# A change to a kernel

A Trainium2 kernel in Tile. Each change is traced through the code before it is run; then its result is given, and at the end why.

## The inputs

From the reference program:

~~~python
D_MODEL = 1024
BATCH = 1
SEQ = 512
DEPTH = 1
D_MIX = D_MODEL
MLSTM_WIDTH = D_MIX // 2
MLSTM_HEADS = 4
MLSTM_HEAD_DIM = MLSTM_WIDTH // MLSTM_HEADS
MLSTM_CHUNK = 64
CONV_WIDTH = 4
POOL_WIDTH = D_MIX - MLSTM_WIDTH
POOL_WINDOWS = (2, 4, 8, 16)
POOL_GROUPS = len(POOL_WINDOWS)
POOL_GROUP_DIM = POOL_WIDTH // POOL_GROUPS
N_IN = 4 * MLSTM_WIDTH + 2 * MLSTM_HEADS + POOL_WIDTH
N_EXPERTS = 32
TOP_K = 4
D_FF = D_MODEL
SWIGLU_LIMIT = 7.0
SWIGLU_ALPHA = 1.702
EXPERT_BLOCK = 128
EPS = 1e-5
CHUNK = 64
N_HEADS_SB = 8
HEAD_DIM_SB = 64
D_SB = N_HEADS_SB * HEAD_DIM_SB
N_GROUPS_SGU = 8
GROUP_DIM_SGU = 64
D_SGU = N_GROUPS_SGU * GROUP_DIM_SGU
SGU_CHUNK = 128
Q_BLOCK = 128
EPS_2 = 1e-6
IN_WIDTHS = (D_SB, D_SB, D_SB, D_SB, D_SGU, D_SGU, D_SGU, D_MODEL, D_MODEL)
D_IN = 4 * D_SB + 3 * D_SGU + 2 * D_MODEL
_drawn_inputs = setup_inputs
def setup_inputs(seed=0):
    out = dict(first_inputs(seed))
    for name, value in second_inputs(seed + 1).items():
        if name != "x":
            out[name + "_2"] = value
    return out
def setup_inputs(seed=0):
    import zlib
    import numpy as np
    out = dict(_drawn_inputs(seed))
    spreads = {}
    factors = {'ig_b': 200.0,
     'b_gate': 8.0,
     'b_up': 8.0,
     'b_down': 8.0,
     'sgu_ln_g_2': 3.307,
     'sgu_ln_b_2': 3.27,
     'b_spatial_2': 2.928}
    for name, (base, spread) in spreads.items():
        noise = np.random.default_rng([zlib.crc32(name.encode()), seed]).standard_normal(out[name].shape)
        drawn = base * np.exp(spread * noise) if base else spread * noise
        out[name] = __import__('jax').numpy.asarray(drawn.astype(out[name].dtype))
    for name, factor in factors.items():
        out[name] = (out[name] * factor).astype(out[name].dtype)
    return out
~~~

## The kernel

This version passes the check below. Parts that the changes do not touch are left out, as marked.

~~~python
import math
from contextlib import ExitStack
import concourse.bass as bass
import concourse.tile as tile
from concourse import mybir
F32 = mybir.dt.float32
F32R = mybir.dt.float32r
BF = mybir.dt.bfloat16
I32 = mybir.dt.int32
U32 = mybir.dt.uint32
AF = mybir.ActivationFunctionType
OP = mybir.AluOpType
X = mybir.AxisListType.X
S, D, P = 512, 1024, 128
NTC = S // P
KD = D // P
H1 = 4
H2, DH2 = 8, 64
NE, TOPK = 32, 4
C = 112
DW, FW = 9, 11
NR = 2
DE, DE2 = 5, 4
IN_ORDER = {mybir.EngineType.DVE, mybir.EngineType.Activation, mybir.EngineType.SP}
LAG = 2
N8, N4 = 17, 14
FILL = [[(0, 2), (0, 3)], [(1, 0)], [(1, 1), (1, 2)], [(1, 3)], [(0, 0), (0, 1)]]
ALL = slice(None)
def f32(ap):
    return ap.bitcast(F32)
def sl(pair, *idx):
    return pair[0][idx], pair[1][idx]
def row(ap, n):
    return bass.AP(tensor=ap.tensor, offset=ap.offset, ap=[[0, P], [1, n]])
class K:
    def __init__(self, tc, ctx, a):
        self.tc, self.nc, self.a = tc, tc.nc, a
        nc = self.nc
        self.c = c = ctx.enter_context(tc.tile_pool(name="consts", bufs=1))
        self.w = ctx.enter_context(tc.tile_pool(name="work", bufs=1))
        self.ps = ctx.enter_context(tc.tile_pool(name="psum", bufs=1, space=bass.MemoryType.PSUM))
        dr = ctx.enter_context(tc.tile_pool(name="dram", bufs=1, space=bass.MemoryType.DRAM))
        self.h2d = dr.tile([S, D], F32, name="h2d")
        self.x1d = dr.tile([S + C, D], F32, name="x1d")
        self.y1d = dr.tile([S, D], F32, name="y1d")
        self.half = None
        self.fixed, self.ready = None, []
        self.specs, self.loaded, self.used, self.depth = [], [], 0, 2
        self.stop = math.inf
        jp = c.tile([P, P], I32, name="jp")
        nc.gpsimd.iota(jp, pattern=[[1, P]], base=0, channel_multiplier=-1)
        self.jp = jp
        self.ident = c.tile([P, P], F32, name="ident")
        nc.vector.tensor_scalar(self.ident, jp, 0.0, None, op0=OP.is_equal)
        self.neghalf, self.one, self.zero, self.eps = (c.tile([P, 1], F32, name=n) for n in ("neghalf", "one", "zero", "eps"))
        for t, v in ((self.neghalf, -0.5), (self.one, 1.0), (self.zero, 0.0), (self.eps, 1e-5)):
            nc.vector.memset(t, v)
        self.posm = c.tile([P, NTC, NE], F32, name="posm")
        self.entry = c.tile([P, NTC, NE, 5], BF, name="entry")
        self.most = c.tile([P, 1], F32, name="most")
    def b8(self, name, shape=(P, 4, S), dt=F32):
        if self.fixed:
            return self.fixed[name]
        return self.w.tile(list(shape), dt, name=name, tag="b8", bufs=N8)
    def b4(self, name, shape=(P, D), dt=F32):
        if self.fixed:
            return self.fixed[name]
        return self.w.tile(list(shape), dt, name=name, tag="b4", bufs=N4)
    def tmp(self, name, shape=(P, S), dt=F32):
        return self.b4(name, shape, dt)
    def bank2(self, name, shape=(P, 2, S)):
        if self.fixed:
            return self.fixed[name]
        return self.ps.tile(list(shape), F32, name=name, tag="A", bufs=3)
    def bank(self, name, shape=(P, S)):
        if self.fixed:
            t = self.fixed["bank"]
            return t if len(shape) == 2 else t.rearrange("p (a b) -> p a b", b=shape[2])
        return self.ps.tile(list(shape), F32, name=name, tag="B", bufs=2)
    def mm_bank(self):
        if self.half is None:
            self.half = self.bank2("mm")
            return self.half[:, 0]
        t, self.half = self.half[:, 1], None
        return t
    def small(self, name, shape, dt=F32, bufs=1):
        return self.c.tile(list(shape), dt, name=name, tag=name, bufs=bufs)
    def fetch(self, n):
        while len(self.loaded) < min(self.used + n, len(self.specs), self.stop):
            src = self.specs[len(self.loaded)]
            t = self.b8("wr", (P, 2048))
            n_ = src.shape[1] * src.shape[2]
            self.onsync = self.nc.sync.dma_start(t[:, :n_].rearrange("p (a b) -> p a b", a=src.shape[1]), src)
            self.loaded.append((t, n_))
    def split(self, t, n, later=None):
        hi, lo = self.b8("wh", (P, 2048), F32R), self.b8("wl", (P, 2048), F32R)
        self.nc.scalar.copy(hi[:, :n], t[:, :n])
        def low():
            self.nc.vector.tensor_tensor(lo[:, :n], t[:, :n], f32(hi[:, :n]), op=OP.subtract)
        if later is None:
            low()
        else:
            later.append(low)
        return hi, lo
    def next_w(self, later=None):
        if self.ready:
            self.fetch(self.depth)
            return self.ready.pop(0)
        self.fetch(1)
        t, n = self.loaded[self.used]
        self.loaded[self.used] = None
        r = self.split(t, n, later)
        self.used += 1
        self.fetch(self.depth)
        return r
    def wblock(self, ntile=2, ncol=512):
        out = []
        for _ in range(ntile):
            hi, lo = self.next_w()
            out += [(hi[:, o:o + ncol], lo[:, o:o + ncol]) for o in range(0, 2048, ncol)]
        return out
    def hilo(self, src, hi, lo):
        self.nc.scalar.copy(hi, src)
        return self.nc.vector.tensor_tensor(lo, src, f32(hi), op=OP.subtract)
    def mm3(self, ps, l, r, start, stop):
        mm = self.nc.tensor.matmul
        mm(ps, l[0], r[0], start=start, stop=False)
        mm(ps, l[1], r[0], start=False, stop=False)
        mm(ps, l[0], r[1], start=False, stop=stop)
    def rstd(self, ss, scale, eps, n=1):
        m, r = self.small("ms%d" % n, [P, n], bufs=2), self.small("rs%d" % n, [P, n], bufs=2)
        self.nc.gpsimd.tensor_scalar(m, ss, scale, eps, op0=OP.mult, op1=OP.add)
        e = self.neghalf if n == 1 else self.neghalf.to_broadcast([P, n])
        self.nc.gpsimd.tensor_tensor(r, m, e, op=OP.pow)
        return r
    def norm(self, h, x, junk, eps, g):
        ss = self.small("ss", [P, 1], bufs=4)
        sq = self.nc.scalar.activation(junk, x, AF.Square, accum_out=ss)
        return sq, self.nc.vector.scalar_tensor_tensor(h, x, self.rstd(ss, 1.0 / D, eps), g, op0=OP.mult, op1=OP.mult)
    def transposes(self, src, use):
        n = src.shape[0]
        for k0 in range(0, src.shape[1] // P, 4):
            pt = self.bank("tp", (P, 4, P))[:, :, :n]
            for i in range(4):
                self.nc.tensor.transpose(pt[:, i], src[:, (k0 + i) * P:(k0 + i + 1) * P], self.ident[:n, :n])
            use(k0, pt)
    def new_hT(self):
        self.hT = [(self.b8("hTh", dt=F32R), self.b8("hTl", dt=F32R)) for _ in range(2)]
    def hT_chunk(self, h, c):
        s = slice(c * P, (c + 1) * P)
        def use(k0, pt):
            self.ondve = self.hilo(pt, *sl(self.hT[k0 // 4], ALL, ALL, s))
        self.transposes(h, use)
    def hT_at(self, kk, s=ALL):
        return sl(self.hT[kk // 4], ALL, kk % 4, s)
    def proj_T(self, w, m):
        p = self.mm_bank()
        for kk in range(KD):
            self.mm3(p, sl(w[kk], ALL, slice(m * P, (m + 1) * P)), self.hT_at(kk), kk == 0, kk == KD - 1)
        return p
    def proj_N(self, w, c, order=range(KD), p=None):
        p = self.mm_bank() if p is None else p
        for i, kk in enumerate(order):
            self.mm3(p, self.hT_at(kk, slice(c * P, (c + 1) * P)), w[i], i == 0, i == KD - 1)
        return p
def weight_order(a):
    def cols(w, c0, n=512):
        kt = min(2048 // n, w.shape[0] // P)
        return [w[r:r + kt * P, c0:c0 + n].rearrange("(a p) c -> p a c", p=P) for r in range(0, w.shape[0], kt * P)]
    def rows(w):
        return [w[r:r + 2 * P].rearrange("(a p) c -> p a c", p=P) for r in range(0, D, 2 * P)]
# ... lines 172 to 189 left out
def front(k):
# ... lines 191 to 193 left out
    xt = [k.b4("xt%d" % c) for c in range(NTC)]
    g1, junk, v = k.b4("g1"), k.b4("junk"), k.b8("v", (P, NTC, H1, P + 1))
    nc.gpsimd.memset(v[:, :, :, P:], 1.0)
    k.new_hT()
    later, wv, ps = [], [], {}
    def weights():
        hi, lo = k.next_w(later)
        wv.extend((hi[:, o:o + S], lo[:, o:o + S]) for o in range(0, 2048, S))
    def product(c, i):
        if i == 0:
            ps[c] = k.mm_bank()
        for n, (l, r) in enumerate(((0, 0), (1, 0), (0, 1))):
            for kk in range(4 * i, 4 * i + 4):
                nc.tensor.matmul(ps[c], k.hT_at(kk, slice(c * P, (c + 1) * P))[l], wv[kk][r],
                                 start=(n == 0 and kk == 0), stop=(n == 2 and kk == KD - 1))
        if i == 1:
            nc.scalar.copy(v[:, c, :, :P], ps[c].rearrange("p (h d) -> p h d", h=H1))
    def normed(c):
        k.norm(xt[c], xt[c], junk, 1e-5, g1)
    with tc.manual_schedule(engines=IN_ORDER | {mybir.EngineType.PE}):
        nc.sync.dma_start(xt[0], x[0])
        nc.sync.dma_start(g1, row(a["norm1_g"], D))
        k.fetch(1)
        nc.sync.dma_start(xt[1], x[1])
        k.fetch(2)
        for c in (2, 3):
            nc.sync.dma_start(xt[c], x[c])
        normed(0)
        weights()
# ... lines 223 to 239 left out
        product(3, 1)
    k.depth = 4
    cw, psc, gb8 = k.small("cw", [P, 8, 4]), k.small("psc", [P, 4]), k.small("gb8", [8, 1])
    for t, n in ((gb8, "gate_b"), (cw, "conv_w"), (psc, "pool_scale")):
# ... lines 244 to 246 left out
    ins = nc.scalar.activation(gsb[:8], pg[:8], AF.Identity, bias=gb8)
# ... lines 248 to 261 left out
    nc.vector.tensor_tensor_scan(b, k.one.to_broadcast([P, S]), z, 0.0, op0=OP.mult, op1=OP.add)
# ... lines 263 to 265 left out
    ins = nc.scalar.activation(em, em, AF.Exp, scale=-1.0)
# ... lines 267 to 269 left out
    def conv(p, blk):
        raw, acc = k.tmp("craw"), k.tmp("cacc")
        nc.scalar.copy(raw, p)
        nc.vector.tensor_scalar(acc, raw, cw[:, blk, 3:4], None, op0=OP.mult)
        for j in (2, 1, 0):
            d = 3 - j
            nc.vector.scalar_tensor_tensor(acc[:, d:], raw[:, :S - d], cw[:, blk, j:j + 1], acc[:, d:], op0=OP.mult, op1=OP.add)
        return acc
    def silu(acc, scale, out):
        sg = k.tmp("csg")
        with tc.issue_after(ins.ins):
            last = nc.scalar.activation(sg, acc, AF.Sigmoid)
        nc.vector.scalar_tensor_tensor(out, acc, scale, sg, op0=OP.mult, op1=OP.mult)
        return last
# ... lines 284 to 303 left out
    def pool(g):
# ... lines 305 to 309 left out
        for lvl in range(g + 1):
            d = 1 << lvl
            dst = src if (g - lvl) % 2 == 0 else k.tmp("pp")
            nc.vector.tensor_tensor(dst[:, d:], cur[:, d:], cur[:, :S - d], op=OP.add)
            nc.gpsimd.tensor_copy(dst[:, :d], cur[:, :d])
# ... lines 315 to 320 left out
    def out_gate(c):
        if c == 0:
            k.fw = k.wblock()
        p = k.proj_N(k.fw, c)
        if c < 2:
            nc.scalar.copy(so[:, c], p)
        else:
            with tc.issue_after(last.ins):
                nc.scalar.activation(so[:, c], p, AF.Sigmoid)
    nm = k.b8("nm")
    rs = k.small("rr", [P, H1, NTC])
    with tc.issue_after(last.ins):
        pre = nc.scalar.preload_act_table_set("natural_log_exp_and_others")
    def maxima(h):
        mm = k.b4("Mbd", (P, 2, S))
        Mb, Md = mm[:, 0], mm[:, 1].rearrange("p (c t) -> p c t", t=P)
        i1 = nc.gpsimd.partition_broadcast(Mb, M[32 * h:32 * h + 1, :])
        return Mb, Md, i1, nc.vector.tensor_tensor(Md, Mb.rearrange("p (c t) -> p c t", t=P), later[:, None, :].to_broadcast([P, 4, P]), op=OP.add)
    def weights(h, mm):
        Mb, Md = mm
        Es = []
        for j in range(NTC):
# ... lines 343 to 345 left out
            E = t[:, o:o + n]
            o += n
            Es.append(E)
            with tc.issue_after(pre.ins):
                ins = nc.scalar.activation(E[:, :P], Md[:, j], AF.Exp, bias=Gc[:, j, h:h + 1], scale=-1.0)
                if n > P:
                    ins = nc.scalar.activation(E[:, P:], Mb[:, j * P + P:], AF.Exp, bias=Gc[:, j, h:h + 1], scale=-1.0)
        return Es, ins
    *mm, onpool, ondve = maxima(0)
    for f, i in FILL[H1]:
        (pool, out_gate)[f](i)
    Es, last = weights(0, mm)
    for h in range(H1):
        if h + 1 < H1:
            *mm, onpool, ondve = maxima(h + 1)
        pn = k.bank2("pn")
        pn = pn[:, :, :2 * (P + 1)].rearrange("p a (b w) -> p a b w", b=2)
        for j in range(NTC):
            n0 = j * P
            pS, E = k.bank("pS")[:, :S - n0], Es[j]
            nc.tensor.matmul(pS, kT[:, h, n0:n0 + P], qT[:, h, n0:], start=True, stop=True)
            nc.vector.tensor_tensor(E, pS, E, op=OP.mult)
            for c in range(j, NTC):
                nc.tensor.matmul(pn[:, c // 2, c % 2], E[:, (c - j) * P:(c - j + 1) * P], v[:, j, h],
                                 start=(j == 0 and c % 2 == 0), stop=(j == c), skip_group_check=True)
        if h + 1 < H1:
            Es, last = weights(h + 1, mm)
        R, mu, ss = (k.small(n_, [P, NTC], bufs=2) for n_ in ("R", "hmu", "hss"))
        R4, den = R.rearrange("p (a b) -> p a b", a=2), pn[:, :, :, P]
        nc.scalar.activation(R4, den, AF.Abs)
# ... lines 376 to 393 left out
    for g in range(4):
        p = k.mm_bank()
        nc.tensor.matmul(p, pw[:, g], pooled[:, g], start=True, stop=True)
        yp = k.tmp("yp")
        nc.scalar.activation(yp, p, AF.Copy, scale=psc[:, g:g + 1])
        k.hilo(yp, *k.hT_at(4 + g))
    with tc.issue_after(last.ins):
        nc.scalar.activation(so[:, :2], so[:, :2], AF.Sigmoid)
    for c in range(NTC):
# ... lines 403 to 407 left out
    x1 = [k.b4("x1%d" % c) for c in range(NTC)]
    g2, g2c, br, wr = k.b4("g2"), k.small("g2c", [P, KD]), k.small("br", [P, NE]), k.small("wrt", [P, KD, NE])
    with tc.issue_after(onpool.ins), tc.issue_after(ondve.ins):
        for c in range(NTC):
            nc.gpsimd.dma_start(x1[c], x[c])
        nc.gpsimd.dma_start(g2, row(a["norm2_g"], D))
        nc.gpsimd.dma_start(g2c, a["norm2_c"])
        nc.gpsimd.dma_start(wr, a["w_router"].rearrange("(k p) e -> p k e", p=P))
        nc.gpsimd.dma_start(br, row(a["b_router"], NE))
        nc.vector.tensor_tensor(wr, wr, g2c[:, :, None].to_broadcast([P, KD, NE]), op=OP.mult)
        biases(k)
    r = Routes(k)
    k.xgs = [k.b4("xg%d" % i) for i in range(2)]
    with tc.issue_after(onpool.ins):
        for t in k.xgs:
            nc.gpsimd.memset(t, 0.0)
        zero = nc.gpsimd.dma_start(k.x1d[S:], k.xgs[0][:C])
    k.depth = DW
    lg0, ss = r.lg, k.small("ssr", [P, NTC, 3])
    for i in range(2):
# ... lines 428 to 430 left out
        for c in range(NTC):
            nc.vector.tensor_tensor(x1[c][:, cols], k.proj_N(w, c, order), x1[c][:, cols], op=OP.add)
            y = k.b4("h2")
            nc.scalar.activation(y[:, cols], x1[c][:, cols], AF.Square, scale=D ** -0.5, accum_out=ss[:, c, i:i + 1])
            for o in range(i + 1 if i else 0):
                half = slice(512 * o, 512 * (o + 1))
                nc.vector.tensor_tensor(y[:, half], x1[c][:, half], g2[:, half], op=OP.mult)
            ht = k.tmp("ht", (P, 4, P))
            k.transposes(x1[c][:, cols], lambda _, pt: nc.scalar.copy(ht, pt))
            pl = k.bank("plg")
            for kk in range(4):
                nc.tensor.matmul(pl[:, :NE], ht[:, kk], wr[:, 4 * i + kk], start=(kk == 0), stop=(kk == 3))
            if i == 0:
                nc.vector.tensor_copy(lg0[:, c], pl[:, :NE])
                with tc.issue_after(zero.ins):
                    nc.gpsimd.tensor_scalar(ss[:, c, :1], ss[:, c, :1], 1e-5, None, op0=OP.add)
                continue
# ... lines 448 to 452 left out
            nc.vector.scalar_tensor_tensor(lg0[:, c], lg0[:, c], rs, br, op0=OP.mult, op1=OP.add)
            k.onact = nc.scalar.activation(y, y, AF.Copy, scale=rs)
            sent = nc.scalar.dma_start(k.h2d[c * P:(c + 1) * P, :], y)
            if c == NTC - 1:
                with tc.issue_after(sent.ins):
                    nc.scalar.dma_start(k.x1d[c * P:(c + 1) * P, :], x1[c])
            r.chunk(c, pl, rs)
    k.routes = r
def biases(k):
    nc, a = k.nc, k.a
# ... lines 463 to 477 left out
class Routes:
# ... lines 479 to 482 left out
        k.slots = k.small("slots", [P, C])
        nc.gpsimd.iota(io, pattern=[[1, P]], base=1, channel_multiplier=0)
        nc.vector.tensor_copy(k.slots, io[:, :C])
        self.tri, self.ones = k.small("tri", [P, P], BF), k.small("onesb", [P, P], BF)
        nc.vector.tensor_scalar(self.tri, k.jp, 0.0, None, op0=OP.is_gt)
        nc.vector.memset(self.ones, 1.0)
        pc, k.spare, k.row1 = k.small("pc", [P, 1], I32), k.small("pf", [P, 1]), k.small("row1", [P, 1])
        nc.gpsimd.iota(pc, pattern=[[1, 1]], base=1, channel_multiplier=1)
        nc.vector.tensor_copy(k.row1, pc)
        nc.vector.tensor_scalar(k.spare, pc, float(S - 1), None, op0=OP.add)
        for c in range(NTC):
            nc.vector.memset(k.entry[:, c, :, 1], float(c * P - S))
        self.lg, self.v8 = k.small("lg", [P, NTC, NE]), k.small("v8", [P, NTC, 8])
        self.mb = k.small("mb", [P, NTC, NE], BF)
        self.first = k.small("first", [P, NTC, 2, C], BF)
    def chunk(self, c, p, r):
        k, nc = self.k, self.k.nc
        lg, v8 = self.lg[:, c], self.v8[:, c]
        nc.vector.scalar_tensor_tensor(lg, p[:, :NE], r, lg, op0=OP.mult, op1=OP.add)
        nc.vector.max(v8, lg)
        nc.vector.memset(v8[:, TOPK:], 3e38)
        rest = k.small("rest", [P, NE], bufs=2)
        nc.vector.match_replace(rest, v8, lg, -3e38)
        nc.vector.tensor_tensor(self.mb[:, c], rest, lg, op=OP.not_equal)
        pp = k.bank("ppos")
        for cc in range(c + 1):
            nc.tensor.matmul(pp[:, :NE], self.tri if cc == c else self.ones, self.mb[:, cc], start=(cc == 0), stop=(cc == c))
        nc.vector.scalar_tensor_tensor(k.posm[:, c], pp[:, :NE], 1.0, self.mb[:, c], op0=OP.add, op1=OP.mult)
        for e in range(2):
            nc.vector.tensor_scalar(self.first[:, c, e], k.slots, k.posm[:, c, e:e + 1], None, op0=OP.is_equal)
            if e == 0:
                words(k, k.entry[:, c, :, 0], k.posm[:, c])
    def gates(self):
        k, nc = self.k, self.k.nc
        T = NTC
        gs, gd, rem = k.small("gs", [P, T]), k.small("gd", [P, T, NE]), k.small("rem", [P, T, NE])
        nc.vector.tensor_tensor(gd, self.lg, self.v8[:, :, 0:1].to_broadcast([P, T, NE]), op=OP.subtract)
        nc.scalar.activation(gd, gd, AF.Exp)
        nc.vector.tensor_tensor(gd, gd, self.mb, op=OP.mult)
        nc.vector.tensor_reduce(gs, gd, axis=X, op=OP.add)
        nc.vector.reciprocal(gs, gs)
        nc.vector.tensor_tensor(gd, gd, gs[:, :, None].to_broadcast([P, T, NE]), op=OP.mult)
        parts = [k.entry[:, :, :, i] for i in (2, 3, 4)]
        nc.vector.tensor_copy(parts[0], gd)
        nc.vector.tensor_tensor(rem, gd, parts[0], op=OP.subtract)
        nc.vector.tensor_copy(parts[1], rem)
        nc.vector.tensor_tensor(rem, rem, parts[1], op=OP.subtract)
        nc.vector.tensor_copy(parts[2], rem)
        pt = k.bank("ptot")
        for c in range(T):
            nc.tensor.matmul(pt[:, :NE], self.ones, self.mb[:, c], start=(c == 0), stop=(c == T - 1))
        nc.vector.tensor_reduce(k.most, pt[:, :NE], axis=X, op=OP.max)
def words(k, out, places):
    k.nc.vector.tensor_scalar(out, places, -1.0, k.row1, op0=OP.mult, op1=OP.add)
def rows_of(k, tok, ti, tf):
    placed = k.nc.vector.tensor_scalar(ti, tok, k.spare[:C], None, op0=OP.add)
    k.nc.vector.tensor_scalar(tf, tok, k.spare[:C], None, op0=OP.add)
    return placed
def at_slots(k, places):
    shp = [P, NTC, C]
    return k.slots[:, None, :].to_broadcast(shp), places[:, :, None].to_broadcast(shp)
def lists(k, places, entries, name):
    nc, n = k.nc, places.shape[2]
    pt = k.bank("pl")
    for e in range(n):
        if n == 1:
            oh = k.routes.first[:, :, 0]
        else:
            if e % 4 == 0:
                oh4 = k.b4("oh4", (P, 4, NTC, C), BF)
            oh = oh4[:, e % 4]
        nc.vector.tensor_tensor(oh, *at_slots(k, places[:, :, e]), op=OP.is_equal)
        for c in range(NTC):
            nc.tensor.matmul(pt[:C, 8 * e:8 * e + 5], oh[:, c], entries[:, c, e], start=(c == 0), stop=(c == NTC - 1))
    L = pt[:C, :8 * n].rearrange("p (e w) -> p e w", w=8)
    tok = k.small("tok" + name, [P, n], bufs=2)[:C]
    nc.vector.tensor_reduce(tok, L[:, :, :2], axis=X, op=OP.add)
    ti, tf, ga = (k.small(t + name, [P, n], dt, bufs=2)[:C] for t, dt in (("ti", I32), ("tf", F32), ("ga", F32)))
    rows_of(k, tok, ti, tf)
    nc.vector.tensor_reduce(ga, L[:, :, 2:5], axis=X, op=OP.add)
    return [(ti[:, e:e + 1], ga[:, e:e + 1], tf[:, e:e + 1]) for e in range(n)]
def first_rows(k):
    nc, pt = k.nc, k.bank("pl")
    for e in range(2):
        for c in range(NTC):
            for i in range(2):
                nc.tensor.matmul(pt[:C, e:e + 1], k.routes.first[:, c, e], k.entry[:, c, e, i:i + 1],
                                 start=(c + i == 0), stop=(c + i == NTC))
    ti, tf = k.small("ti2", [P, 2], I32)[:C], k.small("tf2", [P, 2])[:C]
    return ti, tf, rows_of(k, pt[:C, :2], ti, tf)
def first_gates(k):
    nc, pt = k.nc, k.bank("pl")
    for e in range(2):
        for c in range(NTC):
            nc.tensor.matmul(pt[:C, 4 * e:4 * e + 3], k.routes.first[:, c, e], k.entry[:, c, e, 2:], start=(c == 0), stop=(c == NTC - 1))
    ga = k.small("ga2", [P, 2])[:C]
    nc.vector.tensor_reduce(ga, pt[:C, :8].rearrange("p (e w) -> p e w", w=4)[:, :, :3], axis=X, op=OP.add)
    return ga
def moe(k):
    nc, tc, a = k.nc, k.tc, k.a
    xgs = k.xgs
    def gather(xg, rows):
        nc.gpsimd.indirect_dma_start(out=xg[:C], out_offset=None, in_=k.h2d,
                                     in_offset=bass.IndirectOffsetOnAxis(ap=rows, axis=0),
                                     bounds_check=S - 1, oob_is_err=False)
    def add_rows(y, rows):
        nc.gpsimd.indirect_dma_start(out=k.x1d, out_offset=bass.IndirectOffsetOnAxis(ap=rows, axis=0),
                                     in_=y[:C], in_offset=None, bounds_check=S + C - 1, oob_is_err=False, compute_op=OP.add)
    info = {}
    def listed(e0, n):
        es = slice(e0, e0 + n)
        info.update(zip(range(e0, e0 + n), lists(k, k.posm[:, :, es], k.entry[:, :, es], str(n))))
    ti, tf, placed = first_rows(k)
    for e in range(2):
        gather(xgs[e], ti[:, e:e + 1])
    k.fetch(FW)
    k.depth = 9
    bias, sel, self_ = k.bias, k.sel, k.self_
    def parts_T(src, name):
        hl = k.b4(name + "h", (P, KD, C), F32R), k.b4(name + "l", (P, KD, C), F32R)
        def use(k0, pt):
            k.ondve = k.hilo(pt, *sl(hl, ALL, slice(k0, k0 + 4)))
        k.transposes(src[:C], use)
        return hl
    def product(xT, b, one_of, get, steps=()):
        steps = iter(steps)
        p = k.bank2("pe")
        for i in range(2):
            nc.tensor.matmul(p[:C, i], one_of.to_broadcast([64, C]), b[:, i * 512:(i + 1) * 512], start=True, stop=False)
        hi, o = None, 0
        for kk in range(KD):
            if hi is None or o == hi.shape[1]:
                (hi, lo), o = get(), 0
            xh, xl = xT[0][:, kk], xT[1][:, kk]
            for n_, (l, r) in enumerate(((xh, hi), (xh, lo), (xl, hi))):
                for j in range(2):
                    nc.tensor.matmul(p[:C, j], l, r[:, o + j * 512:o + (j + 1) * 512], start=False, stop=(kk == KD - 1 and n_ == 2))
            o += D
            if o == hi.shape[1]:
                next(steps, None)
        return p[:C].rearrange("p a b -> p (a b)")
    lim = 7.0 / (1.0 + math.exp(-1.702 * 7.0))
    def gate(xT, one_of, get):
        p = product(xT, bias[0], one_of, get)
        sg = k.b4("sg")[:C]
        nc.scalar.activation(sg, p, AF.Sigmoid, scale=1.702)
        nc.vector.tensor_tensor(sg, p, sg, op=OP.mult)
        return sg
    def up(sg, xT, one_of, get):
        p = product(xT, bias[1], one_of, get)
        u = k.b4("u")[:C]
        nc.vector.tensor_scalar(u, p, 8.0, -6.0, op0=OP.min, op1=OP.max)
        nc.vector.scalar_tensor_tensor(u, sg, lim, u, op0=OP.min, op1=OP.mult)
        return u
    def down(aT, one_of, get, steps=()):
        return product(aT, bias[2], one_of, get, steps)
    def result(p, rows, g):
        y = k.b4("y")[:C]
        nc.scalar.activation(y, p, AF.Copy, scale=g)
        add_rows(y, rows)
    def longer_lists():
        trips = k.small("trips", [P, 1], I32)
        nc.vector.tensor_scalar(trips, k.most, float(C), float(NE), op0=OP.is_gt, op1=OP.mult)
        n = nc.values_load(trips[0:1, 0:1], min_val=0, max_val=NE)
        k4 = (P, KD, C)
        t = {"wr": k.b4("lwr"), "wh": k.b4("lwh", dt=F32R), "wl": k.b4("lwl", dt=F32R),
             "xh": k.b4("lxh", k4, F32R), "xl": k.b4("lxl", k4, F32R), "sg": k.b4("lsg"), "u": k.b4("lu")}
        for n_, i in t.items():
            nc.gpsimd.memset(i if n_ == "u" else f32(i[:, 0, :1]) if n_[0] == "x" else f32(i[:, :1]), 0.0)
        t["pe"], t["bank"] = k.bank2("lpe"), k.bank("lb")
        nc.vector.memset(t["pe"][:, 0, :1], 0.0)
        nc.vector.memset(t["bank"][:, :1], 0.0)
        t["ah"], t["al"], t["y"] = t["xh"], t["xl"], t["sg"]
        k.fixed = t
        with tc.For_i(0, n) as ev:
            one = bass.ds(ev, 1)
            pe, ae = k.small("pe", [P, NTC, 1]), k.small("ae", [P, NTC, 1, 5], BF)
            sf, sr = k.small("sf", [64, 1]), k.small("sr", [64, 1], F32R)
            nc.vector.tensor_copy(pe, k.posm[:, :, one])
            nc.vector.tensor_copy(ae, k.entry[:, :, one, :])
            nc.vector.tensor_copy(sf, self_[:, one])
            nc.vector.tensor_copy(sr, sf)
            ws = [a[w][one].rearrange("e r c -> (e r) c") for w in ("w_gate", "w_up", "w_down")]
            for r in range(1, -(-S // C)):
                pr = k.small("pr", [P, NTC, 1], bufs=2)
                nc.vector.tensor_scalar(pr, pe, -float(r * C), None, op0=OP.add)
                words(k, ae[:, :, :, 0], pr)
                (ti, ga, _), = lists(k, pr, ae, "x")
                gather(t["u"], ti)
                def stream():
                    for w in ws:
                        for r0 in range(0, D, P):
                            wr = k.b8("wr")
                            nc.sync.dma_start(wr, w[r0:r0 + P])
                            yield k.split(wr, D)
                it = stream()
                get = lambda: next(it)
                xT = parts_T(t["u"], "x")
                u = up(gate(xT, sr, get), xT, sr, get)
                result(down(parts_T(u, "a"), sr, get), ti, ga)
        k.fixed = None
    def weighted(p, g):
        y, yl = k.b4("yh", dt=F32R)[:C], k.b4("yl", dt=F32R)[:C]
        nc.scalar.activation(y, p, AF.Copy, scale=g)
        nc.vector.scalar_tensor_tensor(yl, p, g, f32(y), op0=OP.mult, op1=OP.subtract)
        return y, yl
    def next_aT(out):
        yield
        out.append(parts_T(u, "a"))
        yield
    with tc.issue_after(k.onact.ins), tc.issue_after(placed.ins):
        k.ready = [k.next_w() for _ in range(NR)]
        k.routes.gates()
        ga = first_gates(k)
    for i in range(2):
        info[i] = ti[:, i:i + 1], ga[:, i:i + 1], tf[:, i:i + 1]
    longer_lists()
    xT = parts_T(xgs[0], "x")
    for e in range(NE + 1):
        if e % 8 == 4 and e + 4 < NE:
            listed(e + 4, 8)
        if e < NE:
            one = sel[:, e:e + 1]
            sg = gate(xT, one, k.next_w)
        if e == 1:
            listed(2, 6)
            gather(xgs[0], info[2][0])
        if e == NE - 2:
            k.stop = k.used + 24
            places(k, [info[NE - 2][2], info[NE - 1][2]])
        if 0 < e < NE:
            aT = parts_T(u, "a")
        if e < NE:
            u = up(sg, xT, one, k.next_w)
        if e + 1 < NE:
            xT = parts_T(xgs[(e + 1) % 2], "x")
        if 0 < e < NE - 2:
            gather(xgs[e % 2], info[e + 2][0])
        if e:
            d = e - 1
            rows, g, tf = info[d]
            if d < NE - 2:
                result(down(aT, sel[:, d:d + 1], k.next_w), rows, g)
            elif d == NE - 2:
                k.depth = DE
                aT1 = []
                p = down(aT, sel[:, d:d + 1], k.next_w, next_aT(aT1))
            else:
                with tc.manual_schedule(engines=IN_ORDER):
                    before_last(k)
                    k.depth = DE2
                    k.ready = [k.next_w() for _ in range(4)]
                    ys = [weighted(p, info[d - 1][1])]
                    p = down(aT1[0], sel[:, d:d + 1], k.next_w)
                    k.wv = [k.next_w()]
                    ys.append(weighted(p, g))
                    later = []
                    k.wv.append(k.next_w(later))
                    next_norms(k, ys, later.pop())
def before_last(k):
    nc = k.nc
    k.xs = [k.b8("xs%d" % i, (P, 2, D)) for i in range(2)]
    k.gf, k.g2 = k.b4("gf"), k.b4("gg")
    def load(c):
        nc.sync.dma_start(k.xs[c // 2][:, c % 2], k.x1d[c * P:(c + 1) * P, :])
    k.stop += 2
    k.fetch(6)
    load(0)
    nc.sync.dma_start(k.gf, row(k.a["normf_g"], D))
    load(1)
    nc.sync.dma_start(k.g2, row(k.a["norm_g_2"], D))
    load(2)
    load(3)
    k.stop = math.inf
def places(k, tfs):
    nc = k.nc
    io, iof, k.ohs = k.tmp("io5", dt=I32), k.tmp("iof5"), k.b4("ohT", (P, 2, S), F32R)
    nc.gpsimd.iota(io, pattern=[[1, S]], base=0, channel_multiplier=0)
    nc.vector.tensor_copy(iof, io)
    for n, tf in enumerate(tfs):
        nc.vector.tensor_scalar(k.ohs[:C, n], iof[:C], tf, None, op0=OP.is_equal)
def next_norms(k, ys, low):
    nc = k.nc
    k.new_hT()
    hs, y1s, rs = {}, {}, {}
    def squares(c):
        p, x = k.bank2("pc"), k.xs[c // 2][:, c % 2]
        h, y1 = hs[c], y1s[c] = k.b4("h"), k.b4("y1")
        for i in range(2):
            parts = [(0, ys[0][0]), (0, ys[0][1]), (1, ys[1][0]), (1, ys[1][1])]
            for m, (n, y) in enumerate(parts):
                nc.tensor.matmul(p[:, i], k.ohs[:C, n, c * P:(c + 1) * P], y[:, 512 * i:512 * (i + 1)], start=(m == 0), stop=(m == 3))
        nc.vector.tensor_tensor(x, p.rearrange("p a b -> p (a b)"), x, op=OP.add)
        st = k.small("st", [P, 2], bufs=2)
        nc.scalar.activation(h, x, AF.Square, accum_out=st[:, :1])
        nc.vector.tensor_tensor(y1, x, k.gf, op=OP.mult)
        nc.scalar.activation(h, y1, AF.Square, accum_out=st[:, 1:])
        m, r = k.small("st_m", [P, 2], bufs=2), k.small("st_r", [P, 2], bufs=2)
        nc.gpsimd.tensor_scalar(m[:, :1], st[:, :1], 1.0 / D, 1e-5, op0=OP.mult, op1=OP.add)
        nc.gpsimd.tensor_scalar(st[:, :1], m[:, :1], 1e-6, None, op0=OP.mult)
        nc.gpsimd.tensor_scalar(m[:, 1:], st[:, 1:], 1.0 / D, None, op0=OP.mult)
        nc.gpsimd.tensor_tensor(m[:, 1:], m[:, 1:], st[:, :1], op=OP.add)
        k.onpool = nc.gpsimd.tensor_tensor(r, m, k.neghalf.to_broadcast([P, 2]), op=OP.pow)
        rs[c] = r
    def normed(c):
        nc.vector.scalar_tensor_tensor(hs[c], y1s[c], rs[c][:, 1:], k.g2, op0=OP.mult, op1=OP.mult)
    def transposed(c):
        k.hT_chunk(hs[c], c)
        k.onact = nc.scalar.activation(y1s[c], y1s[c], AF.Copy, scale=rs[c][:, :1])
        nc.scalar.dma_start(k.y1d[c * P:(c + 1) * P, :], y1s[c])
    squares(0)
    low()
    normed(0)
    squares(1)
    transposed(0)
    for c in range(1, NTC):
        normed(c)
        if c + 1 < NTC:
            squares(c + 1)
        transposed(c)
def back(k):
    nc, tc, a = k.nc, k.tc, k.a
    v = k.b8("v")
    wv = [(hi[:, o:o + 512], lo[:, o:o + 512]) for hi, lo in k.wv for o in range(0, 2048, 512)]
    for c in range(NTC):
        nc.scalar.copy(v[:, c], k.proj_N(wv, c))
    k.depth = 4
    with tc.issue_after(k.ondve.ins), tc.issue_after(k.onact.ins):
        w = k.wblock()
    qT, kT = k.b8("qT"), k.b8("kT")
    for m in range(4):
        nc.scalar.activation(qT[:, m], k.proj_T(w, m), AF.Copy, scale=DH2 ** -0.5)
# ... lines 815 to 822 left out
    bs = k.small("bs", [P, 8])
    with tc.issue_after(k.onpool.ins), tc.issue_after(kc.ins):
        nc.gpsimd.dma_start(wsT, a["w_spatial"])
        nc.gpsimd.memset(wsT[64:, :, :64], 0.0)
        nc.gpsimd.dma_start(bs, a["b_spatial"])
        nc.gpsimd.dma_start(ln[:, 0], row(a["sgu_ln_g"], S))
        nc.gpsimd.dma_start(ln[:, 1], row(a["sgu_ln_b"], S))
    k.depth = 2
    av = k.b8("av")
    vn, u = k.b8("vn", (P, 8, NTC, 64)), k.b8("u")
    def spatial(h):
        if h % 4 == 0:
            k.sw = k.wblock()
        c = h % 4
        p = k.proj_N(k.sw, c, p=k.bank("ps"))
        if h < 4:
            nc.scalar.copy(vn[:, :, c, :], p.rearrange("p (g d) -> p g d", g=8))
        else:
            nc.scalar.copy(u[:, c], p)
    with tc.issue_after(kc.ins):
        pre = nc.scalar.preload_act_table_set("natural_log_exp_and_others")
    units = []
# ... lines 845 to 852 left out
    def weights(unit):
        n = D if len(unit) == 3 else S
        z, e = k.bank2("z")[:, :, :n // 2], k.b4("e", (P, n))
        e2 = e.rearrange("p (a b) -> p a b", a=2)
        for h, c, o in unit:
            rows, blk, w = slice(DH2 * (h % 2), DH2 * (h % 2 + 1)), h // 2, (c + 1) * P
            zc, o = z[:, 2 * o // n], o % (n // 2)
            nc.tensor.matmul(zc[:, o:o + w], qT[rows, blk, c * P:w], kT[rows, blk, :w], start=(o == 0), stop=True, skip_group_check=True)
            nc.tensor.matmul(zc[:, o + c * P:o + w], idb, neg, start=False, stop=True, skip_group_check=True)
        nc.vector.tensor_scalar(e2, z, 40.0, None, op0=OP.min)
        nc.scalar.activation(e, e, AF.Exp)
# ... lines 864 to 868 left out
    def values(unit, z, e, pas):
        n = e.shape[1]
        for o in range(0, n, P):
            i = o % (n // 2)
            nc.tensor.transpose(z[:, 2 * o // n, i:i + P], e[:, o:o + P], k.ident)
        t = k.b4("wT", (P, n))
        nc.scalar.copy(t.rearrange("p (a b) -> p a b", a=2), z)
        for h, c, o in unit:
            pa = pas.get(h // 2)
            if pa is None:
                pa = pas[h // 2] = k.bank("pa", (P, NTC, P))
            for j in range(c + 1):
                nc.tensor.matmul(pa[:, c, DH2 * (h % 2):DH2 * (h % 2 + 1)], t[:, o + j * P:o + (j + 1) * P], v[:, j, h * DH2:(h + 1) * DH2],
                                 start=(h % 2 == 0 and c == 3 and j == 0), stop=(j == c), skip_group_check=True)
    todo, pas, k.half = [], {}, None
    with tc.issue_after(pre.ins):
        for i in range(len(units) + LAG):
            if i < len(units):
                *ze, last = weights(units[i])
                todo.append((units[i], *ze))
# ... lines 889 to 894 left out
            values(unit, z, e, pas)
            if len(unit) == 2:
                b = unit[0][0] // 2
                nc.scalar.copy(av[:, :, b * P:(b + 1) * P], pas[b])
    def gated_T(p, y, yT, c):
        s = k.tmp("sz")
        nc.scalar.activation(s, p, AF.Sigmoid)
        nc.vector.tensor_tensor(s, p, s, op=OP.mult)
        nc.vector.tensor_tensor(s, s, y, op=OP.mult)
        k.transposes(s, lambda _, pt: k.hilo(pt, *sl(yT, ALL, ALL, slice(c * P, (c + 1) * P))))
    def gelus(ins):
        with tc.issue_after(ins.ins):
            for c in range(NTC):
                nc.scalar.activation(vn[:, :, c, :], vn[:, :, c, :], AF.Gelu_apprx_tanh)
            ins = nc.scalar.activation(u, u, AF.Gelu_apprx_tanh)
        for c in range(NTC):
            group_norm(c)
        return ins
# ... lines 913 to 925 left out
    def branch(y, g, use, between=lambda ins: ins):
        ins = last
        for i in range(2):
            w = k.wblock()
            for m in range(4):
                p = k.proj_T(w, m)
                with tc.issue_after(ins.ins):
                    sg = nc.scalar.activation(g[i][:, m], p, AF.Sigmoid)
            if i == 0:
                ins = between(sg)
        for i in range(2):
            w = k.wblock(1)
            for m in range(4):
# ... lines 939 to 941 left out
                use(i, m, p)
    yaT = (k.b8("yaTh", dt=F32R), k.b8("yaTl", dt=F32R))
    w = k.wblock()
    with tc.issue_after(last.ins):
        for c in range(NTC):
            gated_T(k.proj_N(w, c), av[:, c], yaT, c)
    k.depth = 1
    ga = [k.b8("ga%d" % i) for i in range(2)]
    branch(yaT, ga, lambda i, m, p: nc.vector.tensor_tensor(ga[i][:, m], p, ga[i][:, m], op=OP.mult), gelus)
    for g in range(8):
        p = k.bank("pmix")
        nc.tensor.matmul(p[:, :256], wsT[:, g], vn[:, g].rearrange("p n d -> p (n d)"), start=True, stop=True)
        ug = u[:, :, g * 64:(g + 1) * 64]
        nc.vector.scalar_tensor_tensor(ug, p[:, :256].rearrange("p (n d) -> p n d", n=NTC), bs[:, g:g + 1], ug, op0=OP.add, op1=OP.mult)
    ybT = (k.b8("ybTh", dt=F32R), k.b8("ybTl", dt=F32R))
    w = k.wblock()
    for c in range(NTC):
        gated_T(k.proj_N(w, c), u[:, c], ybT, c)
    gb = [k.b8("gb%d" % i) for i in range(2)]
    def merge(i, m, p):
        if not (i or m):
            k.new_hT()
        nc.vector.tensor_tensor(gb[i][:, m], p, gb[i][:, m], op=OP.mult)
        nc.vector.tensor_tensor(gb[i][:, m], ga[i][:, m], gb[i][:, m], op=OP.add)
        k.hilo(gb[i][:, m], *k.hT_at(4 * i + m))
    branch(ybT, gb, merge)
# ... lines 968 to 974 left out
    def out(c):
        for i in range(2):
            cols = slice(512 * i, 512 * (i + 1))
            nc.vector.scalar_tensor_tensor(x3[c][:, cols], x3[c][:, cols], ms[:, c, 2:3], fg[:, cols], op0=OP.mult, op1=OP.mult)
            nc.sync.dma_start(a["out"][c * P:(c + 1) * P, cols], x3[c][:, cols])
# ... lines 980 to 994 left out
def whole(tc, a):
    with ExitStack() as ctx:
        k = K(tc, ctx, a)
        front(k)
        moe(k)
        back(k)
_OUT = (1, S, D)
def _laid_out(i):
    import numpy as np
    def cols(v):
        return v.reshape(-1, P).T
    one = {n: i[n][0] for n in ("x", "norm1_g", "w_in", "w_out", "pool_w", "norm2_g", "w_router", "b_router", "w_gate",
                                "b_gate", "w_up", "b_up", "w_down", "b_down")}
# ... lines 1008 to 1018 left out
def kernel(**inputs):
# ... lines 1020 to 1024 left out
    aps = {n: nc.dram_tensor("in_" + n, v.shape, mybir.dt.from_np(v.dtype), kind="ExternalInput").ap()
           for n, v in arrays.items()}
    out = nc.dram_tensor("out_0", _OUT, F32, kind="ExternalOutput").ap()
# ... lines 1028 to 1033 left out
~~~

## The check

Each version is built for the chip and then run in the instruction-level simulator with its race detector on. The run must end, and the outputs must be finite and agree with the reference within bounds. A version can fail by a data race, a semaphore race, a deadlock, NaN or inf, wrong values, a read of memory that it has not written, or a refusal by the build. The simulator fills memory that was never written with NaN and refuses most reads of bytes that still belong to an earlier tile. Tile gives a tile its slot at its first write; tiles of one tag take their slots in the order in which the code first writes them, while other ready work may be reordered; a deadlock over slots is found when the kernel is built.

## Change 1, to the kernel above

~~~diff
--- before.py
+++ after.py
@@ -18,7 +18,7 @@
 H2, DH2 = 8, 64
 NE, TOPK = 32, 4
 C = 112
-DW, FW = 9, 11
+DW, FW = 10, 11
 NR = 2
 DE, DE2 = 5, 4
 IN_ORDER = {mybir.EngineType.DVE, mybir.EngineType.Activation, mybir.EngineType.SP}
@@ -527,11 +527,12 @@
         nc.vector.tensor_tensor(rem, gd, parts[0], op=OP.subtract)
         nc.vector.tensor_copy(parts[1], rem)
         nc.vector.tensor_tensor(rem, rem, parts[1], op=OP.subtract)
-        nc.vector.tensor_copy(parts[2], rem)
+        ins = nc.vector.tensor_copy(parts[2], rem)
         pt = k.bank("ptot")
         for c in range(T):
             nc.tensor.matmul(pt[:, :NE], self.ones, self.mb[:, c], start=(c == 0), stop=(c == T - 1))
         nc.vector.tensor_reduce(k.most, pt[:, :NE], axis=X, op=OP.max)
+        return ins
 def words(k, out, places):
     k.nc.vector.tensor_scalar(out, places, -1.0, k.row1, op0=OP.mult, op1=OP.add)
 def rows_of(k, tok, ti, tf):
@@ -595,8 +596,7 @@
     ti, tf, placed = first_rows(k)
     for e in range(2):
         gather(xgs[e], ti[:, e:e + 1])
-    k.fetch(FW)
-    k.depth = 9
+    k.depth, k.stop = 9, len(k.loaded)
     bias, sel, self_ = k.bias, k.sel, k.self_
     def parts_T(src, name):
         hl = k.b4(name + "h", (P, KD, C), F32R), k.b4(name + "l", (P, KD, C), F32R)
@@ -690,13 +690,16 @@
         yield
         out.append(parts_T(u, "a"))
         yield
-    with tc.issue_after(k.onact.ins), tc.issue_after(placed.ins):
+    with tc.issue_after(placed.ins):
+        gd = k.routes.gates()
+        ga = first_gates(k)
+    with tc.issue_after(k.onact.ins), tc.issue_after(gd.ins):
         k.ready = [k.next_w() for _ in range(NR)]
-        k.routes.gates()
-        ga = first_gates(k)
     for i in range(2):
         info[i] = ti[:, i:i + 1], ga[:, i:i + 1], tf[:, i:i + 1]
     longer_lists()
+    k.stop = math.inf
+    k.fetch(FW)
     xT = parts_T(xgs[0], "x")
     for e in range(NE + 1):
         if e % 8 == 4 and e + 4 < NE:
~~~

### Trace

1. The diff, hunk by hunk.
- Hunk 1: `DW` goes from 9 to 10. It sets `k.depth` for the last `wblock` call of `front`, and so the number of "wr" tiles on tag `b8` (`N8` = 17 slots).
- Hunk 2: `gates` names and returns the DVE copy into `parts[2]` of `k.entry`.
- Hunk 3: `k.fetch(FW)` leaves the head of `moe`, and `k.stop` becomes `len(k.loaded)`.
- Hunk 4: `gates` and `first_gates` now come before the two `next_w` splits, under `issue_after(placed.ins)` only. The splits follow `k.onact` and `gd`. `k.stop = math.inf` and `k.fetch(FW)` come after `longer_lists()`. It touches tags `b8` and `B`, `k.entry`, `k.ready` and the ACT, DVE and SP queues.

2. Prefetch counters. Let U be `k.used` when `front` ends. Each `next_w` ends with `self.fetch(self.depth)`.
- Before: `front` leaves loaded = U+9 and `k.fetch(FW)` makes it U+11. The two splits give used = U+2, and `fetch(9)` asks for U+11, so nothing is added. The loop is entered with 9 unsplit "wr" tiles.
- After: `front` leaves loaded = U+10 and `k.stop` = U+10. In the splits, `fetch(1)` is already met and indices U and U+1 exist. `fetch(9)` at used = U+2 asks for U+11, and the stop caps it at U+10. The loop is entered with 8 unsplit tiles.
- After the loop, `k.fetch(FW)` gives loaded = U+2+11 = U+13, three new DMAs.

Weight order is unchanged: `specs[len(self.loaded)]` and `self.loaded[self.used]` still advance by one each time.

3. Does `b8` hold through the runtime loop? Live across `For_i` are 8 "wr" tiles and the 4 tiles of `k.ready`, 12 slots against 13 before. In the loop body `k.b8("wr")` returns `self.fixed["wr"]`, a `b4` tile, so the loop takes no `b8` slot. Pressure there drops by one.

4. Does `b8` hold after the loop? The live set is 11 "wr" plus 4 ready tiles, 15 of 17. The first expert, call by call:
- `gate` takes 4 tiles, since each `hi` has 2048 columns and `o += D` uses it in two trips of `kk`.
- Calls 1 and 2 pop `k.ready`. `fetch(9)` wants U+11, which is below U+13, so no DMA is added.
- Call 3 splits index U+2 into two new tiles, which makes 17 of 17. The count fits exactly even if neither ready pair has been released. Used becomes U+3 and "wr" U+2 is freed after its `low()`.
- Call 4 needs two more slots. Ready pair 0 is read only by the matmuls of `kk` = 0 and 1, which need `xT` (`b4`), the bias and the "pe" bank. None of these needs a `b8` slot, so that pair releases. Used becomes U+4 and `fetch(9)` wants U+13, already met.
- From call 5 on, each call adds one DMA and leaves 9 unsplit tiles, the old steady state. At `e == NE - 2` the line `k.stop = k.used + 24` depends on `k.used` alone, which follows the old sequence.

No allocation here waits on a release that sits later in tag order.

5. Does `DW = 10` fit at the end of `front`? `k.depth = DW` precedes the loop `for i in range(2)`, whose weight fetch is in lines 428 to 430, left out; `w` is taken as a two-tile block, as `proj_N` uses `w[i]` for 8 values of `i`. `new_hT` holds 4 `b8` tiles until the last `proj_N`. Let u be `k.used` at the start, so U = u+2.
- First split: 2 tiles, then the fetch goes to u+11, leaving 10 unsplit. The count is 4 + 2 + 10 = 16, with the split source freed after `low()`.
- Second split: 2 more tiles make 18 if all ten stay live. The source of this split, index u+1, is one of those ten, and it is live until its own `low()`. So `hi` takes slot 17, and `lo` would be the 18th.

6. Testing that count against the passing code. With `DW = 9` the same point gives 4 + 2 + 9 + 2 = 17, an exact fit. The passing version then fetches one more, reaching 17 after the source is freed. In its block i = 1, the last fetches behind the first split wait for tiles of block 0, which release after the matmuls of i = 0. So `DW = 9` sits at the limit, provided all four hT tiles and both pairs must be live together. They must: `proj_N` for c = 0 reads `w[0..7]` with all eight `hT_at(kk)`, and the first pair is read again for c = 1, 2, 3. The agreement of 9 with `N8` = 17 supports the count.

7. Following `DW = 10` to its end. Tag order of first writes: hi0, lo0, "wr" up to u+10, hi1, lo1. Live before hi1 are hT (4), pair 0 (2) and "wr" u+1 to u+10 (10), 16 in all. hi1 makes 17. For lo1 a slot must free:
- "wr" u+1 is read by `low()`, the very instruction that writes lo1.
- "wr" u+2 to u+10 are split later in tag order.
- hT is read by `mm3` through block i = 1, which follows `mm(ps, l[0], r[1], ...)` on lo1.
- Pair 0 is read by every chunk. With `order` and `w[i]`, chunk c reads pair 0 for i = 0..3 and pair 1 for i = 4..7. Pair 0 releases only after chunk 3's first half. That needs four accumulations open at once: `mm_bank` gives two halves per "A" tile, so two of 3 slots would do.

This last point corrects step 6. Pair 0 can release without lo1 only if the scheduler issues chunks 1 to 3's first halves ahead of chunk 0's second half. Chunks 0 and 1 share one `bank2` tile in separate banks, and chunks 2 and 3 share another, and ready work may be reordered. Twelve matmuls for each of four chunks need only hT, pair 0 and two "A" tiles. That escape frees two slots, after which lo1 is written.

8. Does the escape repeat? After pair 0 and "wr" u+1 free, the live set is 4 + 2 + 9 = 15, and the fetch of u+11 makes 16. Block 1's second split meets the same 18 and uses the same escape. The "A" slots of block 0 free once the DVE adds into `x1` run, and these need no `b8`. The escape assumes `k.half` is even at entry; the four `mm_bank` calls of the pool loop keep parity, and earlier parity lies in lines left out. With odd parity three "A" tiles are needed, and `bufs=3` still provides them.

9. Hunk 4 ordering. `gates` reads `self.lg`, `v8` and `mb`, all written in `chunk`, and these are tracked tile dependencies. `first_gates` reads `k.entry[:, c, e, 2:]` after `gates` writes it, in code order. The edge from `lo` to `gd` is acyclic, as `gates` needs only small tiles and a `B` bank. `gd.ins` is used like `placed.ins`, both returned by DVE builders. No new operand appears, and no wait is removed except an ordering hint of Exp after `k.onact`.

10. Weighing. No race, unwritten read or value change was found. The riskiest point is the write of lo1 in `low()` at 18 demanded slots of 17, a possible build-time deadlock. It closes because `w[i]` in `proj_N` lets pair 0 finish for all four chunks without lo1, outside any `manual_schedule`. Other `b8` tiles such as `so` are used in lines 403 to 407, before this loop. The forecast is a pass, with deadlock the main alternative.

Verdict before the run: it passes the check (chance of passing: 57 in 100).

### Result

The version deadlocked.

~~~text
DeadlockException: Deadlock detected!
Tile wl_1528 (needed by I-1530, InstTensorTensor from kernel.py::99) is waiting for a slot of tag 'b8' of pool 'work' (bufs=17); all of that tag's slots are held by hTh_1185, hTh_1187, hTl_1186, hTl_1188, wh_1509, wh_1527, wl_1510, wr_1193, wr_1199, wr_1513, wr_1515, wr_1517, wr_1519, wr_1521, wr_1523, wr_1525, wr_985.
Tile lpe_1873 (needed by I-1875, InstMemset from kernel.py::653) is waiting for a slot of tag 'A' of pool 'psum' (bufs=3); all of that tag's slots are held by mm_1467, mm_1592, mm_1714.
If the tiles on a line above must be live at the same time, raise bufs= for their tag or give some of them another tag.
  line 1032, in kernel: with tile.TileContext(nc) as tc:
~~~

## Trying a fix

Step 5 found the eighteenth slot and step 7 its holders: four hT tiles, wh_1509, wl_1510, wh_1527 and ten wr tiles hold all 17 while wl_1528 waits. Step 7's escape did not free one. `DW = 10` adds the tenth wr; the lpe_1873 line likely follows. One fewer prefetch is needed.

~~~diff
--- before.py
+++ after.py
@@ -19,5 +19,5 @@
 NE, TOPK = 32, 4
 C = 112
-DW, FW = 10, 11
+DW, FW = 9, 11
 NR = 2
 DE, DE2 = 5, 4
~~~

At the second split the demand is now 4 + 2 + 9 + 2 = 17, the exact fit of the passing version. The runtime loop is entered with 7 unsplit and 4 ready tiles; `k.fetch(FW)` then adds four DMAs and reaches 15 of 17, and the next split makes 17. The remaining risk is the moved code, the splits after `gd` and the late fetch, which no run has yet tested past this deadlock. A pass is likely. Chance of passing: 86 in 100.

The patched version passed the check.

The run confirms that `DW = 9` cures the fault for the check; the patched version was not run on a chip. It gives up one prefetched `wr` tile at the end of `front`, while the reordered `gates` and the later `k.fetch(FW)` stay. It does not show which matmuls the scheduler had left unordered. That the `lpe_1873` line follows from the first was marked likely, and it vanished with it.

## Why change 1 failed

The rule that decides the case comes from `wblock`, `proj_N` and `N8`: both weight pairs, hT and the prefetch are live together at the second split, so 4 + 4 + `DW` must not exceed 17. Before the change `DW = 9` met that bound exactly, and that alone protected these lines. An early release of pair 0 would have needed an order of matmuls that no printed line enforces. Lines 428 to 430, which take `w`, are left out, so that it is a two-tile block is read from `proj_N`; the holders named in the message agree with it.

On a chip. The build stops while the instructions are being ordered, so no program exists and nothing reaches a chip.

The trace in hindsight. Step 5 reached the cause ("`lo` would be the 18th") and step 6 confirmed it ("So `DW = 9` sits at the limit"). Step 7 then dropped it: "That escape frees two slots, after which lo1 is written." It turned "ready work may be reordered" into a guarantee that the scheduler would run the first halves of chunks 1 to 3 ahead of chunk 0's second half. No printed line orders that, and step 7 did not show that all of those first halves were ready while `lo` waited. The message names mm_1592 and mm_1714, numbered after wl_1528, as holders, so some later accumulations had begun. Still wh_1509 and wl_1510 were held, so the reordering did not go far enough to free pair 0. A count of 18 against 17 should have outranked a possible reordering; step 10 wrongly called it closed.

Step 7's "Chunks 0 and 1 share one `bank2` tile in separate banks, and chunks 2 and 3 share another" is likely false: three `mm` tiles hold tag `A`, and mm_1467 is numbered before wh_1509, which suggests that the first chunk took the second half of an older tile. Step 8 relied on the escape a second time ("meets the same 18 and uses the same escape"), and its later counts assume a release of pair 0 that did not happen. The patched version passed with hunks 2 to 4 in place, which agrees with what steps 3 and 9 say of the runtime loop and of the new order.

To carry over. When a change deepens a weight prefetch on a shared tag, add the prefetched tiles to all tiles that one accumulation reads together, at the last split of the block, and compare with `bufs`. A total above `bufs` should not be counted as closed by a reordering of matmuls unless every matmul that must run to free a slot is shown to be ready without the write that waits for it.
